# A change to a kernel

A Trainium2 kernel in raw Bass. Each change is traced through the code before it is run; then its result is given, and at the end why.

## The inputs

From the reference program:

~~~python
D_MODEL = 1024
BATCH = 1
SEQ = 512
DEPTH = 2
GRID_W = 64
CTX_LEN = 256
N_MIXERS = 2
EXPAND = 2
D_BRANCH = EXPAND * D_MODEL
FNET_GROUPS = 8
FNET_GROUP_DIM = D_BRANCH // FNET_GROUPS
RET_QK_DIM = 256
RET_HEADS = D_MODEL // RET_QK_DIM
RET_V_DIM = D_BRANCH // RET_HEADS
RET_CHUNK = 128
RET_IN_DIM = 2 * RET_HEADS * RET_QK_DIM + 2 * D_BRANCH
ROPE_BASE = 10000.0
EPS = 1e-6
N_FNET_LAYERS = (DEPTH + 1) // 2
N_RET_LAYERS = DEPTH // 2
kernel_name = 'hybrid_fnet_retention_dit_trunk'
_drawn_inputs = setup_inputs
def setup_inputs(seed: int = 0) -> dict:
    key = jax.random.key(seed)
    ks = jax.random.split(key, 16)
    f32 = jnp.float32
    nrm = lambda k, s: jax.random.normal(k, s, f32)
    return {
        'x': nrm(ks[0], (BATCH, SEQ, D_MODEL)),
        'c': nrm(ks[1], (BATCH, D_MODEL)),
        'ctx': nrm(ks[2], (BATCH, CTX_LEN, D_MODEL)),
        'c_ctx': nrm(ks[3], (D_MODEL,)),
        'norm_g': 1.0 + 0.02 * nrm(ks[4], (DEPTH, D_MODEL)),
        'ada_w': nrm(ks[5], (DEPTH, D_MODEL, 3 * D_MODEL)) * (0.5 * D_MODEL ** -0.5),
        'ada_b': 0.01 * nrm(ks[6], (DEPTH, 3 * D_MODEL)),
        'fnet_w_in': nrm(ks[7], (N_FNET_LAYERS, D_MODEL, 2 * D_BRANCH)) * D_MODEL ** -0.5,
        'fnet_w_out': nrm(ks[8], (N_FNET_LAYERS, D_BRANCH, D_MODEL)) * D_BRANCH ** -0.5,
        'ret_w_in': nrm(ks[9], (N_RET_LAYERS, D_MODEL, RET_IN_DIM)) * D_MODEL ** -0.5,
        'ret_w_out': nrm(ks[10], (N_RET_LAYERS, D_BRANCH, D_MODEL)) * D_BRANCH ** -0.5,
        'ret_decay': (-5.0 - jnp.arange(RET_HEADS, dtype=f32))[None, None, :]
                     + 0.1 * nrm(ks[11], (N_RET_LAYERS, 2, RET_HEADS)),
        'final_g': 1.0 + 0.02 * nrm(ks[12], (D_MODEL,)),
    }
def setup_inputs(seed=0):
    import zlib
    import numpy as np
    out = dict(_drawn_inputs(seed))
    spreads = {}
    factors = {'norm_g': 6.865, 'ada_b': 4.977, 'final_g': 2.888}
    for name, (base, spread) in spreads.items():
        noise = np.random.default_rng([zlib.crc32(name.encode()), seed]).standard_normal(out[name].shape)
        drawn = base * np.exp(spread * noise) if base else spread * noise
        out[name] = __import__('jax').numpy.asarray(drawn.astype(out[name].dtype))
    for name, factor in factors.items():
        out[name] = (out[name] * factor).astype(out[name].dtype)
    return out
~~~

## The kernel

This version passes the check below. Parts that the changes do not touch are left out, as marked.

~~~python
from contextlib import ExitStack
import numpy as np
import concourse.bass as bass
from concourse import mybir
F32 = mybir.dt.float32
F32R = mybir.dt.float32r
I32 = mybir.dt.int32
ALU = mybir.AluOpType
ACT = mybir.ActivationFunctionType
P = 128
D = 1024
KT = D // P
LAT, CTX = 512, 256
TOK = LAT + CTX
TT = TOK // P
DB = 2048
FT = DB // P
GROUPS, GDIM = 8, 256
HEADS, QK, DV = 4, 256, 512
# ... lines 20 to 22 left out
HALF = LAT // 2 + 1
CHALF = CTX // 2 + 1
NF = HALF + CHALF
NB = HALF + 1
WCOLS = GDIM + 2
SLOT = 1024
SLOT_ADA0 = 2
SLOT_U = SLOT_ADA0 + 16
SLOT_Z = SLOT_U + 2 * (GROUPS - 1)
Z_PER = 6
SLOT_OUT0 = SLOT_Z + Z_PER * GROUPS
SLOT_HEAD = SLOT_OUT0 + 2 * KT
HEAD_PER = 12
SLOT_OUT1 = SLOT_HEAD + HEAD_PER * HEADS
# ... lines 37 to 43 stand in the diff
PHASES = {
    "start": (0, 3, 0, (0, 0, 0)),
    "u": (SLOT_U, 2, 0, (6, 6, 6)),
    "z": (SLOT_Z, 3, 2, (13, 13, 6)),
    "out0": (SLOT_OUT0, 2, 0, (29, 29, 22)),
    "head": (SLOT_HEAD, 3, 2, (37, 37, 22)),
    "out1": (SLOT_OUT1, 2, 0, (53, 53, 38)),
}
def raw_at(phase, n):
    _, bufs, first, before = PHASES[phase]
    buf = (n + first) % bufs
# ... lines 55 to 57 left out
def dft_tables():
    p = np.arange(P)[:, None, None]
    def phase(tiles, cols, n):
        rows = p + P * np.arange(tiles)[None, :, None]
        return 2 * np.pi * ((rows * np.asarray(cols)[None, None, :]) % n) / n
# ... lines 63 to 65 left out
    lat_cos = np.cos(phase(4, np.arange(NB), LAT)) / np.sqrt(LAT)
# ... lines 67 to 81 left out
FEAT_COLS = 2 * WCOLS
TABLE_COLS = FEAT_COLS + 4 * NB + 4 * (LAT // 2) + 2 * CTX
def build(nc, x_lat, x_ctx, x_rows, small_in, decay_in, stream, tables_in, rope_in, out):
    ctx = ExitStack()
    with ctx:
# ... lines 87 to 90 left out
        ring = sb("ring", [P, 2, 2, SLOT], F32R)
        hreg = sb("hreg", [P, 4 * KT * NF], F32R)
# ... lines 93 to 95 left out
        xreg = sb("xreg", [P, 2 * KT * NF])
# ... lines 97 to 106 left out
        eps = sb("eps", [P, 1])
        dk = sb("dk", [P, 10, 8])
# ... lines 109 to 119 left out
        xl, xc = xreg[:, 0:KT * LAT], xreg[:, KT * LAT:KT * TOK]
# ... lines 121 to 136 left out
        hf = [[hreg[:, (2 * part + kind) * KT * NF:(2 * part + kind + 1) * KT * NF].rearrange(
            "p (k n) -> p k n", k=KT) for kind in range(2)] for part in range(2)]
# ... lines 139 to 141 left out
        y3 = xreg[:, :].rearrange("p (g n) -> p g n", g=GROUPS)
        tables = [wreg[:, TABLE_COLS * i:TABLE_COLS * (i + 1)] for i in range(2)]
# ... lines 144 to 149 left out
        for _ in range(2):
            feat.append(take(2, WCOLS))
            lat_cos.append(take(4, NB))
            lat_sin.append(take(4, LAT // 2))
            ctx_tab.append(take(2, CTX))
        assert at[0] == 2 * TABLE_COLS
# ... lines 156 to 158 left out
        rows = dist[0:4, 0:512]
# ... lines 160 to 163 left out
        def g0(kk, part):
            r = wreg if kk < 8 else hreg
            o = (kk % 8) * 2 * TOK + part * TOK
# ... lines 167 to 171 left out
        def g1(kk, part):
            r = hreg if kk < 12 else wreg
            o = (kk % 12) * 2 * LAT + part * LAT
# ... lines 175 to 190 left out
        log_g = dk[:, 9, :]
        neg_lb = dk[:, 8, 4:8]
        s_small, s_decay, s_feat = sem("small_in"), sem("decay_in"), sem("feat_in")
        s_tok = sem("token_tables_in")
# ... lines 195 to 203 left out
        tab_hi, tab_lo = sem("table_hi_done"), sem("table_lo_done")
# ... lines 205 to 220 left out
        ghi, glo = sem("g_hi_done"), sem("g_lo_done")
# ... lines 222 to 225 left out
        warm, pool_step = sem("root_table_loaded"), sem("gpsimd_step")
# ... lines 227 to 229 left out
        z1_done, vhi, vlo = sem("z1_done"), sem("v_hi_done"), sem("v_lo_done")
# ... lines 231 to 241 left out
        def _(sp):
# ... lines 243 to 248 left out
            sp.dma_start(dk[:, 0, :], decay_in.partition_broadcast(P)).then_inc(s_decay, 16)
            sp.dma_start(xreg[:, 0:FEAT_COLS], tables_in[:, 0:FEAT_COLS]).then_inc(s_feat, 16)
# ... lines 251 to 254 left out
            sp.dma_start(xreg[:, FEAT_COLS:TABLE_COLS],
                         tables_in[:, FEAT_COLS:TABLE_COLS]).then_inc(s_tok, 16)
# ... lines 257 to 267 left out
            with sp.Fori(0, HEADS) as h:
# ... lines 269 to 283 left out
        def _(pool):
# ... lines 285 to 289 left out
            def decay_first():
                d = [dk[:, i, :] for i in range(10)]
# ... lines 292 to 310 left out
            def decay_second():
                d = [dk[:, i, :] for i in range(10)]
# ... lines 313 to 327 left out
                tt(log_g, d[7], d[6], ALU.add)
                ts(dk[:, 8, :], log_g, -1.0, 0.0, ALU.mult, ALU.add)
            pool.memset(ones[:, :], 1.0).then_inc(ones_set, 1)
            pool.memset(ident4[:, :], 0.0).then_inc(ident4_set, 1)
            pool.wait_ge(ident4_set, 1)
            pool.affine_select(out=ident4[:, :], in_=ident4[:, :], compare_op=ALU.not_equal,
                               fill=1.0, base=0, pattern=[[-1, 4]],
# ... lines 335 to 340 stand in the diff
            pool.dma_start(tmp_t[:, :, LAT:TOK],
                           x_ctx.rearrange("p (k t) -> p k t", k=KT)).then_inc(s_xt, 16)
            def nyquist_weights(g):
                pool.wait_ge(wf_lo, KT * g + KT)
                for part in range(2):
                    pool.tensor_copy(nyq_w[part][:, :, g:g + 1],
                                     f32(wf[part][:, :, GDIM:GDIM + 1])).then_inc(nyq_copied, 1)
# ... lines 348 to 365 left out
            def gate_group(p):
                for half in range(2):
                    pool.wait_ge(z_done, 4 * p + (2 * half + 2 + 8))
                    if half:
# ... lines 370 to 374 left out
                    f = 2 * p + half
                    o, n = NF * half, NF * (1 - half)
# ... lines 377 to 417 left out
            def head(h, first):
                if not first:
# ... lines 420 to 426 left out
                if not first:
# ... lines 428 to 430 left out
            with pool.Fori(1, HEADS) as h:
                head(h, False)
            norm_head(HEADS - 1)
            gate_head(HEADS - 1)
# ... lines 435 to 440 left out
        def _(act):
            def hi(phase, n, t, i=0, per=0):
                buf, landed = raw_at(phase, n)
                act.wait_ge(s_raw[buf], raw_step(phase, per) * i + landed if per else landed)
                for a in range(2):
                    c = slice(a * SLOT // 2, (a + 1) * SLOT // 2)
                    act.wait_ge(slot_done, 2 * t + (a + 1 - 4 + DONE0))
                    act.activation(ring[:, n % 2, 0, c], raw[:, buf, c], ACT.Copy).then_inc(hi_done, 1)
            def wf_hi_tiles(g, s):
                for r in range(4 * s, 4 * s + 4):
                    act.wait_ge(wf_mm, KT * g + r + 1)
                    act.activation(wf[0][:, r, :], bank(4 + r % 4, WCOLS), ACT.Copy).then_inc(wf_hi, 1)
# ... lines 453 to 455 left out
            act.activation(tables[0][:, 0:FEAT_COLS], xreg[:, 0:FEAT_COLS],
                           ACT.Copy).then_inc(tab_hi, 1)
            hi("start", 0, 0)
            hi("start", 1, 1)
            def x_root(t):
# ... lines 461 to 466 left out
                act.activation(tok_rstd[:, t:t + 1], tok_ss[:, t:t + 1], ACT.Sqrt, scale=1.0 / D,
                               bias=eps[:, :]).then_inc(tok_root, 1)
            def x_hi(t):
                act.wait_ge(tok_rstd_done, t + 1)
                act.activation(xs[0][:, t, :], x_tok[:, t, :], ACT.Copy,
                               scale=tok_rstd[:, t:t + 1]).then_inc(xs_hi, 1)
            act.wait_ge(eps_set, 1)
            x_root(0)
            x_root(1)
            wf_hi_tiles(0, 0)
            wf_hi_tiles(0, 1)
            for t in range(TT):
# ... lines 479 to 487 stand in the diff
                act.wait_ge(dft_done, k + 1)
                b = bank(2 * (k % 2) + 1)
                for dst, src, n in ((NF, 0, HALF - 2), (HALF, LAT // 2, CHALF),
                                    (NF + HALF - 2, LAT // 2 + CHALF, CHALF - 2)):
                    act.activation(xf[:, k, dst:dst + n], b[:, src:src + n],
                                   ACT.Copy).then_inc(sine_out, 1)
# ... lines 494 to 501 left out
            for k in range(KT):
                for v, kind, a, src, n in TRANSFORM_PARTS:
                    act.activation(hf[0][kind][:, k, a:a + n], xf[:, k, src:src + n], ACT.Copy,
                                   scale=amul[:, 0, k, v:v + 1]).then_inc(hf_hi, 1)
            def copy_q(g):
                act.wait_ge(u_done, g + 1)
                act.wait_ge(ds_done, 2 * g + 2)
                act.activation(q_f, bank(1, NF), ACT.Copy).then_inc(q_copied, 1)
            act.sem_inc(z_done, 8)
            act.wait_ge(rest_done, 1)
            act.activation(dk[:, 7, :], dk[:, 7, :], ACT.Ln).then_inc(ln_done, 1)
# ... lines 513 to 521 left out
            act.activation(rstd0, banks[:, 2 * 512:2 * 512 + TOK], ACT.Copy).then_inc(rstd_row, 1)
# ... lines 523 to 527 left out
            for k in range(KT):
                act.wait_ge(h_made, 2 * k + 2)
                act.activation(h_hi[:, k, :], tmp_t[:, k, :], ACT.Copy).then_inc(hhi_done, 1)
            def g_hi(kk):
                act.wait_ge(gated, 8 * (kk // 2) + 8)
                act.activation(g0(kk, 0), gate0[:, kk, :], ACT.Copy).then_inc(ghi, 1)
            def gates(jj, q, split=None, last=False):
# ... lines 535 to 540 left out
                for half in range(2):
                    for a, b, src in ((0, LAT, bank(3 * q + half)),
                                      (LAT, TOK, bank(3 * q + 2, CTX, CTX * half))):
                        act.activation(one(gate0[:, :, a:b], 2 * j + half), src,
                                       ACT.Silu).then_inc(z_done, 1)
                if split is not None:
                    act.wait_ge(gated, 8 * split + 8)
                    for half in range(2):
                        act.activation(g0_hi_at(2 * split + half), one(gate0, 2 * split + half),
                                       ACT.Copy).then_inc(ghi, 1)
            gates(0, 0)
            gates(0, 1)
            with act.Fori(1, 3) as jj:
                gates(jj, 0, 2 * jj - 2)
                gates(jj, 1, 2 * jj - 1)
            gates(3, 0)
            gates(3, 1, last=True)
# ... lines 558 to 565 left out
            def x1_tile(m, q):
                for v, (a, b, x) in enumerate(((0, LAT, x3), (LAT, TOK, xc3))):
# ... lines 568 to 570 left out
                    act.activation(one(tmp_t[:, :, a:b], m), one(x, m), ACT.Copy,
# ... lines 572 to 574 left out
            x1_tile(0, 0)
            x1_tile(1, 1)
            with act.Fori(1, 3) as jj:
                for q in range(2):
                    hi("out0", 4 + 2 * q + 2 - 4, 4 * jj + (SLOT_OUT0 + 2 * q + 2), jj, 4)
                    hi("out0", 4 + 2 * q + 3 - 4, 4 * jj + (SLOT_OUT0 + 2 * q + 3), jj, 4)
                    x1_tile(2 * jj + q, q)
# ... lines 582 to 590 stand in the diff
                act.activation(rstd_t[:, a:b], banks[:, a:b], ACT.Sqrt, scale=1.0 / D,
                               bias=eps[:, :]).then_inc(root_done, 1)
            def h1_hi(k, v, a, b):
                if v == 0 and k not in (2, 5):
                    act.wait_ge(t_vec, [0, 1, 3, 4, 6, 7].index(k) + 1)
                else:
                    act.wait_ge(t_pool, (2, 5).index(k) + 1 if v == 0 else k + 3)
# ... lines 598 to 612 left out
            def o_root(h):
                act.wait_ge(oss, h + 1)
                act.activation(head_rstd, bank(6), ACT.Sqrt, scale=1.0 / DV,
                               bias=eps[:, :]).then_inc(oroot, 1)
            def g1_hi(kk):
                if kk >= 12:
                    act.wait_ge(ogated, kk + 1)
                act.activation(g1(kk, 0), gate1[:, kk, :], ACT.Copy).then_inc(ghi, 1)
            def head(h, first=False, last=False):
                def used(s):
                    if last and s + 2 >= HEAD_PER:
                        hi("out1", s + 2 - HEAD_PER, SLOT_OUT1 + s + 2 - HEAD_PER)
                    else:
                        hi("head", s + 2, HEAD_PER * h + (SLOT_HEAD + s + 2), h, HEAD_PER)
                def turned_hi(n, dst):
                    for i in range(2):
                        act.wait_ge(summed, 4 * h + 2 * n + i + 1)
                        act.activation(dst[:, i, 0:LAT], turn[2 * i],
                                       ACT.Copy).then_inc(qkhi, 1)
                def silu(i, b):
                    act.activation(one(gate1, 4 * h + i), bank(b), ACT.Silu).then_inc(z1_done, 1)
                used(0)
                if not first:
                    o_root(h - 1)
                used(1)
                turned_hi(0, q_s[0])
                used(2)
                used(3)
                silu(0, 7)
                silu(1, 6)
                used(4)
                used(5)
                act.activation(k_s[0][:, 0, LAT:TOK], bank(3, CTX), ACT.Copy).then_inc(qkhi, 1)
                act.activation(k_s[0][:, 1, LAT:TOK], bank(5, CTX), ACT.Copy).then_inc(qkhi, 1)
                turned_hi(1, k_s[0])
                used(6)
                silu(2, 7)
                used(7)
                act.wait_ge(expo_done, 5 * h + 2)
                act.activation(strip_ctx, strip_ctx, ACT.Exp).then_inc(exp_done, 1)
                act.activation(dexp[:, 0:640], dexp[:, 0:640], ACT.Exp).then_inc(exp_done, 1)
                used(8)
                act.wait_ge(expo_done, 5 * h + 5)
                act.activation(strip_lat, strip_lat, ACT.Exp).then_inc(exp_done, 1)
                used(9)
# ... lines 658 to 676 stand in the diff
                head(h)
# ... lines 678 to 683 stand in the diff
            for kk in range(12, FT):
                g1_hi(kk)
            hi("out1", 4, SLOT_OUT1 + 4)
            hi("out1", 5, SLOT_OUT1 + 5)
            def x2_sq(m, q):
                act.wait_ge(x1_done, m + (2 * KT + 1 + 4))
                act.wait_ge(acc_done, m + (2 * KT + 4))
# ... lines 691 to 701 left out
            for m in range(POOL_TILES):
                act.activation(tmp_t[:, m, 0:LAT], x3[:, m, :], ACT.Copy,
                               scale=g_final[:, m:m + 1]).then_inc(gained, 1)
            act.activation(dk[:, 1, 0:1], eps[:, :], ACT.Sqrt).then_inc(warm, 1)
            x2_sq(7, 1)
            act.wait_ge(sum_sq_done, 3)
            act.activation(rstd_t[:, 0:LAT], bank(0), ACT.Sqrt, scale=1.0 / D,
                           bias=eps[:, :]).then_inc(root_done, 1)
        @block.vector
        def _(dve):
# ... lines 712 to 716 left out
            def lo(phase, n, t):
                buf = raw_at(phase, n)[0]
                for a in range(2):
                    c = slice(a * SLOT // 2, (a + 1) * SLOT // 2)
                    dve.wait_ge(hi_done, 2 * t + (a + 1))
                    dve.tensor_tensor(ring[:, n % 2, 1, c], raw[:, buf, c],
                                      f32(ring[:, n % 2, 0, c]), ALU.subtract).then_inc(split_done, 1)
# ... lines 724 to 728 left out
            def table_lo(n, a, b):
                dve.wait_ge(tab_hi, n)
                dve.tensor_tensor(tables[1][:, a:b], xreg[:, a:b], f32(tables[0][:, a:b]),
                                  ALU.subtract).then_inc(tab_lo, 1)
            def copy_rows(c, used):
                dve.wait_ge(slot_done, 2 * used + (2 + DONE0))
                dve.wait_ge(rows_tr, c + 1)
                dve.tensor_copy(rows, bank(7, parts=4)).then_inc(rows_done, 1)
# ... lines 737 to 740 left out
            def columns(mod, first, n, biases):
                link(dve.tensor_tensor(mod, mod_t[:, first:first + n, 0:4:2],
                                       mod_t[:, first:first + n, 1:4:2], ALU.add))
# ... lines 744 to 755 left out
            dve.memset(eps[:, :], EPS).then_inc(eps_set, 1)
# ... lines 757 to 762 left out
            table_lo(1, 0, FEAT_COLS)
# ... lines 764 to 779 left out
            table_lo(2, FEAT_COLS, FEAT_COLS + 4 * NB)
            table_lo(3, FEAT_COLS + 4 * NB, TABLE_COLS)
# ... lines 782 to 784 left out
            dve.reciprocal(dk[:, 4, :], dk[:, 4, :]).then_inc(rest_done, 1)
# ... lines 786 to 812 left out
            for part in range(2):
                for zeros in (slice(0, HALF, HALF - 1), slice(HALF, NF, CHALF - 1)):
                    dve.tensor_scalar(hf[part][1][:, :, zeros], f32(xf[:, :, zeros]), 0.0, None,
# ... lines 816 to 854 left out
            def gates(jj, q, split=None, first=False, last=False):
# ... lines 856 to 863 left out
                if not first:
                    copy_mod(j + 3)
                if split is not None:
                    for half in range(2):
                        kk = 2 * split + half
# ... lines 869 to 871 left out
            gates(0, 0, first=True)
            gates(0, 1)
            with dve.Fori(1, 3) as jj:
                gates(jj, 0, 2 * jj - 2)
                gates(jj, 1, 2 * jj - 1)
            gates(3, 0)
            gates(3, 1, last=True)
# ... lines 879 to 898 left out
            def x1_tile(m, banks_lc, used):
                dve.wait_ge(slot_done, 2 * used + (2 + DONE0))
# ... lines 901 to 943 left out
            h1_norm(0)
            h1_norm(1)
            for k in range(KT):
                if k == 1:
                    dve.wait_ge(root_done, 2)
                    dve.reciprocal(rstd_t[:, LAT:TOK], rstd_t[:, LAT:TOK]).then_inc(rstd_done, 1)
                h1_norm(k + 2)
# ... lines 951 to 959 stand in the diff
                        dve.wait_ge(ogated, 4 * h + i - 1)
                    dve.tensor_tensor(p_f[:, i % 2, :], bank(2 + i), head_rstd,
                                      ALU.mult).then_inc(onorm, 1)
            def g1_lo(kk):
                dve.wait_ge(ghi, FT + kk + 1)
                dve.tensor_tensor(g1(kk, 1), gate1[:, kk, :], f32(g1(kk, 0)),
                                  ALU.subtract).then_inc(glo, 1)
            def head(h, first=False, last=False):
                lf, nlb = dk[:, 9, bass.ds(h, 1)], dk[:, 8, bass.ds(h + 4, 1)]
                def used(s):
                    if last and s + 2 >= HEAD_PER:
                        lo("out1", s + 2 - HEAD_PER, SLOT_OUT1 + s + 2 - HEAD_PER)
                    else:
                        lo("head", s + 2, HEAD_PER * h + (SLOT_HEAD + s + 2))
                def turns(n, a, b):
                    for dst, src, w in ((0, a, cos_t), (1, b, sin_t), (2, a, sin_t), (3, b, cos_t)):
                        dve.tensor_tensor(turn[dst], bank(src), w, ALU.mult).then_inc(turned, 1)
                def part_lo(n, dst, src):
                    dve.wait_ge(qkhi, 6 * h + n)
                    dve.tensor_tensor(dst[1], src, f32(dst[0]), ALU.subtract).then_inc(qklo, 1)
# ... lines 980 to 992 stand in the diff
                part_lo(3, both(k_s, 0, LAT, TOK), bank(3, CTX))
                dve.wait_ge(qklo, 6 * h + 2)
                turns(1, 2, 4)
                part_lo(4, both(k_s, 1, LAT, TOK), bank(5, CTX))
                part_lo(5, both(k_s, 0, 0, LAT), turn[0])
                part_lo(6, both(k_s, 1, 0, LAT), turn[2])
                used(6)
# ... lines 1000 to 1004 left out
                used(7)
# ... lines 1006 to 1013 left out
                used(8)
                dve.wait_ge(exp_done, 3 * h + 3)
                dve.scalar_tensor_tensor(out=strip_lat, in0=dist[:, 0:896], scalar=0.0, in1=strip_lat,
                                         op0=ALU.is_equal, op1=ALU.add).then_inc(strip_done, 1)
                used(9)
                used(10)
                for t in range(TT):
# ... lines 1021 to 1027 stand in the diff
                             strip_ctx[:, P * (5 - t):P * (5 - t) + LAT])
                    dve.wait_ge(score_done, 6 * h + t + 1)
                    if t >= 2:
                        dve.wait_ge(plo, 6 * h + t - 1)
                    dve.scalar_tensor_tensor(out=p_f[:, t % 2, :], in0=bank(6 + t % 2),
                                             scalar=QK ** -0.5, in1=strip, op0=ALU.mult,
                                             op1=ALU.mult).then_inc(pf_done, 1)
                if not first:
                    dve.wait_ge(ogated, 4 * h)
# ... lines 1037 to 1056 stand in the diff
            for kk in range(12, FT):
                g1_lo(kk)
            lo("out1", 4, SLOT_OUT1 + 4)
            lo("out1", 5, SLOT_OUT1 + 5)
            dve.wait_ge(ogated, FT)
            dve.memset(acc_t[:, 0:LAT], 0.0).then_inc(acc_done, 1)
            def x2_tile(m, b, used):
                dve.wait_ge(slot_done, 2 * used + (2 + DONE0))
# ... lines 1065 to 1096 left out
        def _(pe):
# ... lines 1098 to 1101 left out
            def split(t, half):
                pe.wait_ge(split_done, 2 * t + (half + 1 + SPLIT0))
            def part_of(par, col, n=P):
                return tuple(ring[:, par, part, col:col + n] for part in range(2))
            def h_part(k, a, b):
                return h_hi[:, k, a:b], h_lo[:, k, a:b]
            def project(par, t, chunks):
                for half in range(2):
                    split(t, half)
                    for k in range(4 * half, 4 * half + 4):
                        for a, b, o in chunks:
                            last = mm3(o, part_of(par, P * k), h_part(k, a, b), k == 0, k == KT - 1)
# ... lines 1114 to 1123 stand in the diff
                        for i, (a, b, o) in enumerate(chunks[tile]):
                            opens, closes = group_ends(shared, i, tile)
                            last = mm3(o, part_of(k // 4, 2 * P * (k % 4) + P * tile),
                                       h_part(k, a, b), k == 0 and opens, k == KT - 1 and closes)
                    if k % 2:
                        last.then_inc(slot_done, 1)
                    if k == KT // 2 and between is not None:
                        between()
            def both_chunks(lat, ctx_out):
                return (0, LAT, lat), (LAT, TOK, ctx_out)
            def transform_weights(g, t):
                for r in range(KT):
                    if r % 4 == 0:
                        split(t + r // 4, 0)
                        split(t + r // 4, 1)
                    if r >= 4:
                        pe.wait_ge(wf_lo, KT * g + (r - 3))
                    for d in range(2):
                        last = mm3(bank(4 + r % 4, WCOLS), part_of(r // 4, 512 * d + P * (r % 4)),
                                   (feat[0][:, d, :], feat[1][:, d, :]), d == 0, d == 1)
# ... lines 1144 to 1153 stand in the diff
                    if k == 0:
# ... lines 1155 to 1161 stand in the diff
                pe.wait_ge(rows_done, c + 2)
                pe.wait_ge(mod_copied, c + 1)
                pe.sem_inc(turning, 1)
                for i in range(4):
                    last = pe.transpose(bank(6, 4, 4 * i), rows[:, P * i:P * i + P], ident4[:, :])
                last.then_inc(rows_tr, 1)
            pe.sem_inc(slot_done, DONE0)
# ... lines 1169 to 1176 left out
            for k in range(KT):
# ... lines 1178 to 1183 left out
                for out, table, t0, n in ((bank(b, NB), lat_cos, 0, 4),
                                          (bank(b + 1, LAT // 2), lat_sin, 0, 4),
                                          (bank(b + 1, CTX, LAT // 2), ctx_tab, 4, 2)):
                    for t in range(n):
                        last = mm3(out, x_part(t0 + t), (table[0][:, t, :], table[1][:, t, :]),
                                   t == 0, t == n - 1)
                last.then_inc(dft_done, 1)
                if k % 2 == 0 and k > 0:
                    turn_rows(k // 2 - 1)
# ... lines 1193 to 1199 stand in the diff
                for k in range(KT):
                    pe.wait_ge(wf_lo, KT * g + (k + 1))
                    if first:
                        pe.wait_ge(hf_lo, 4 * k + 4)
                    for kind in range(2):
                        last = mm3(bank(kind, NF), tuple(w[:, k, P * kind:P * kind + P] for w in wf),
                                   (hf[0][kind][:, k, :], hf[1][kind][:, k, :]), k == 0, k == KT - 1)
# ... lines 1207 to 1210 left out
            fourier(0, first=True)
# ... lines 1212 to 1224 left out
            pe.wait_ge(rstd_row, 1)
            for k in range(KT):
                last = mm3(bank(2, NF, parts=GROUPS), (nyq_w[0][:, k, :], nyq_w[1][:, k, :]),
                           (hf[0][0][:, k, :], hf[1][0][:, k, :]), k == 0, k == KT - 1)
            last.then_inc(nyq_mm, 1)
            def gates(jj, q, first=False, ready=None):
                j = 2 * jj + q
# ... lines 1232 to 1242 stand in the diff
            pe.wait_ge(wf_lo, KT * GROUPS)
            gates(0, 1)
            with pe.Fori(1, 4) as jj:
                gates(jj, 0)
                gates(jj, 1)
            def out_pair(t, chunks, g, ready, between=None, shared=False):
                for kk in range(FT):
                    if kk % 2 == 0:
                        split(t + kk // 4, kk // 2 % 2)
                    pe.wait_ge(glo, ready + kk + 1)
                    for tile in range(2):
                        for i, (a, b, o) in enumerate(chunks[tile]):
                            opens, closes = group_ends(shared, i, tile)
# ... lines 1256 to 1260 left out
                    if kk == 3 and between is not None:
                        between()
            def out_tile(t, chunks, g):
                for kk in range(FT):
                    if kk % 4 == 0:
                        split(t + kk // 8, kk // 4 % 2)
                    for a, b, o in chunks:
# ... lines 1268 to 1272 left out
            out_pair(SLOT_OUT0, [both_chunks(bank(i), bank(2, CTX, CTX * i)) for i in range(2)],
                     g0, 0, between=lambda: turn_rows(CHUNKS - 1), shared=True)
# ... lines 1275 to 1291 left out
            def head(h, first=False):
                at = lambda s: HEAD_PER * h + (SLOT_HEAD + s)
                def lat(s, b):
                    project(s % 2, at(s), ((0, LAT, bank(b)),))
                def lat_pair(s, b0, b1, ready=None, between=None):
                    project_pair(at(s), [((0, LAT, bank(b0)),), ((0, LAT, bank(b1)),)], ready, between)
                if first:
                    pe.wait_ge(root_done, 2)
# ... lines 1300 to 1305 stand in the diff
                lat_pair(2, 7, 6)
                if first:
                    pe.wait_ge(hlo_done, 3 * KT)
                else:
                    pe.wait_ge(onorm, 4 * h)
                project_pair(at(4), [both_chunks(bank(2), bank(3, CTX)),
                                     both_chunks(bank(4), bank(5, CTX))])
                pe.wait_ge(z1_done, 4 * h + 1)
                lat(6, 7)
                pe.wait_ge(turned, 8 * h + 8)
                pe.wait_ge(qklo, 6 * h + 4)
                for s in range(7, 11):
                    for i in range(2):
                        split(at(s), i)
                        k = 2 * (s - 7) + i
                        for t in range(TT):
# ... lines 1322 to 1332 stand in the diff
                        last = mm3(bank(6 + t % 2),
                                   (k_s[0][:, i, P * t:P * t + P], k_s[1][:, i, P * t:P * t + P]),
                                   (q_s[0][:, i, :], q_s[1][:, i, :]), i == 0, i == 1)
                    last.then_inc(score_done, 1)
# ... lines 1337 to 1345 stand in the diff
                    for i in range(4):
                        last = mm3(bank(2 + i),
                                   (v_s[0][:, t, P * i:P * i + P], v_s[1][:, t, P * i:P * i + P]),
                                   (p_s[0][:, t % 2, :], p_s[1][:, t % 2, :]), t == 0, t == TT - 1)
                    last.then_inc(pv_done, 1)
                    if t + 2 < TT:
                        scores(t + 2)
            head(0, first=True)
# ... lines 1354 to 1359 stand in the diff
            pe.wait_ge(oroot, HEADS)
            for q in range(2):
                out_tile(SLOT_OUT1 + 4 + 2 * q, ((0, LAT, bank(7 - q)),), g1)
            with pe.Fori(2, 4) as jj:
                for q in range(2):
                    pe.wait_ge(x1_done, 2 * jj + (q + 2 * KT + 3))
                    out_tile(4 * jj + (SLOT_OUT1 + 2 * q), ((0, LAT, bank(7 - q)),), g1)
# ... lines 1367 to 1370 left out
def wide(w, first, k):
    return w[2 * P * k:2 * P * (k + 1), first:first + 512].reshape(2, P, 512).transpose(
        1, 0, 2).reshape(P, SLOT)
def pairs(w, rows, cols):
    part = w[rows][:, cols]
    return [part[4 * P * i:4 * P * (i + 1)].reshape(4, P, 2 * P).transpose(1, 0, 2).reshape(P, SLOT)
            for i in range(len(rows) // (4 * P))]
def weight_stream(ada_w, fnet_in, fnet_out, ret_in, ret_out):
    i = np.arange(P)
    all_rows = np.arange(D)
    feats = [np.concatenate([GDIM * g + i, GDIM * g + np.where(i == 0, P, GDIM - i)])
             for g in range(GROUPS)]
    def group(g):
        w = fnet_in[:, GDIM * g:GDIM * (g + 1)].T.reshape(2, P, 2, 512)
        return [w[:, :, s, :].transpose(1, 0, 2).reshape(P, SLOT) for s in range(2)]
    def ada(c):
        layer, first = c // 6, 512 * (c % 6)
        return [wide(ada_w[layer], first, k) for k in range(4)]
    slots = group(0)
    for c in range(4):
        slots += ada(c)
# ... lines 1392 to 1398 stand in the diff
        for m in range(2, KT):
            for half in range(2):
                found.append(mtile(w[D * half:D * half + D], P * m + i))
        return found
    slots += output(fnet_out[order])
    quarter = QK // 4
    x1 = np.concatenate([np.arange(quarter), 2 * quarter + np.arange(quarter)])
    for h in range(HEADS):
        halves = np.concatenate([QK * h + x1, QK * h + x1 + quarter])
        z0 = 2 * D + DB + DV * h
        q = pairs(ret_in, all_rows, halves)
        k = pairs(ret_in, all_rows, D + halves)
        v = [wide(ret_in, 2 * D + DV * h, n) for n in range(4)]
        z01 = pairs(ret_in, all_rows, z0 + np.arange(2 * P))
        z23 = [mtile(ret_in, z0 + P * n + i) for n in (2, 3)]
        slots += q + z01 + k + z23[0:1] + v + z23[1:2]
    slots += output(ret_out)
    assert len(slots) == SLOTS
    return np.stack(slots)
# ... lines 1418 to 1447 left out
~~~

## The check

Each version is built for the chip and then run in the instruction-level simulator with its race detector on. The run must end, and the outputs must be finite and agree with the reference within bounds. A version can fail by a data race, a semaphore race, a deadlock, NaN or inf, wrong values, a read of memory that it has not written, or a refusal by the build. The simulator fills memory that was never written with NaN and refuses most reads of bytes that still belong to an earlier tile.

## Change 1, to the kernel above

~~~diff
--- before.py
+++ after.py
@@ -37,7 +37,7 @@
 SLOTS = SLOT_OUT1 + 2 * KT
 RAW_BUFS = 3
 CHUNKS = 4 + GROUPS
-V_BANK = (2, 3, 4, 5, 0, 1)
+V_BANK = (0, 2, 3, 4, 5, 1)
 POOL_TILES = 3
 DONE0 = 4
 SPLIT0 = 6
@@ -335,6 +335,10 @@
                                channel_multiplier=1).then_inc(ident4_set, 1)
             pool.wait_ge(s_decay, 16)
             decay_first()
+            pool.wait_ge(tab_hi, 1)
+            pool.wait_ge(s_tok, 16)
+            for a, b in ((FEAT_COLS, FEAT_COLS + 4 * NB), (FEAT_COLS + 4 * NB, TABLE_COLS)):
+                pool.tensor_copy(tables[0][:, a:b], xreg[:, a:b]).then_inc(tab_hi, 1)
             pool.wait_ge(xs_lo, TT)
             pool.dma_start(tmp_t[:, :, 0:LAT],
                            x_lat.rearrange("p (k t) -> p k t", k=KT)).then_inc(s_xt, 16)
@@ -479,9 +483,6 @@
                 if t >= 1 and t + 1 < TT:
                     x_root(t + 1)
                 x_hi(t)
-            act.wait_ge(s_tok, 16)
-            for a, b in ((FEAT_COLS, FEAT_COLS + 4 * NB), (FEAT_COLS + 4 * NB, TABLE_COLS)):
-                act.activation(tables[0][:, a:b], xreg[:, a:b], ACT.Copy).then_inc(tab_hi, 1)
             hi("start", 2, 2)
             hi("start", 3, 3)
             for k in range(KT):
@@ -582,9 +583,9 @@
             hi("out0", 14, SLOT_OUT0 + 14)
             hi("out0", 15, SLOT_OUT0 + 15)
             x1_tile(6, 0)
+            act.activation(dk[:, 1, 0:1], eps[:, :], ACT.Sqrt).then_inc(warm, 1)
             hi("head", 0, SLOT_HEAD)
             hi("head", 1, SLOT_HEAD + 1)
-            act.activation(dk[:, 1, 0:1], eps[:, :], ACT.Sqrt).then_inc(warm, 1)
             x1_tile(7, 1)
             def root(n, a, b):
                 act.wait_ge(sum_sq_done, n + 1)
@@ -658,19 +659,20 @@
                 used(10)
                 for t in range(TT):
                     act.activation(v_s[0][:, t, :], bank(V_BANK[t]), ACT.Copy).then_inc(vhi, 1)
-                used(11)
-                silu(3, 7)
                 if last:
                     act.wait_ge(ogated, 12)
                 for t in range(TT):
+                    if t == 2:
+                        used(11)
+                        silu(3, 0)
                     act.wait_ge(pf_done, 6 * h + t + 1)
                     if t >= 2:
                         act.wait_ge(pv_done, 6 * h + t - 1)
                     act.activation(p_s[0][:, t % 2, :], p_f[:, t % 2, :],
                                    ACT.Copy).then_inc(phi, 1)
-                    if last:
-                        g1_hi(2 * t)
-                        g1_hi(2 * t + 1)
+                    if last and t >= 2:
+                        g1_hi(2 * t - 4)
+                        g1_hi(2 * t - 3)
             head(0, first=True)
             with act.Fori(1, HEADS - 1) as h:
                 o_squares(h - 1)
@@ -678,6 +680,8 @@
             o_squares(HEADS - 2)
             head(HEADS - 1, last=True)
             o_squares(HEADS - 1)
+            for kk in range(8, 12):
+                g1_hi(kk)
             o_root(HEADS - 1)
             hi("out1", 2, SLOT_OUT1 + 2)
             hi("out1", 3, SLOT_OUT1 + 3)
@@ -951,9 +955,10 @@
                 h1_low(k, 0, 0, LAT)
             for k in range(KT):
                 h1_low(k, 1, LAT, TOK)
-            def o_norm(h):
+            def o_rstd(h):
                 dve.wait_ge(oroot, h + 1)
                 dve.reciprocal(head_rstd, head_rstd).then_inc(orstd, 1)
+            def o_norm(h):
                 dve.wait_ge(orstd, h + 1)
                 for i in range(4):
                     if i >= 2:
@@ -980,13 +985,15 @@
                 def both(t, i, a, b):
                     return t[0][:, i, a:b], t[1][:, i, a:b]
                 used(0)
+                if not first:
+                    o_rstd(h - 1)
                 used(1)
                 turns(0, 0, 1)
                 part_lo(1, both(q_s, 0, 0, LAT), turn[0])
                 part_lo(2, both(q_s, 1, 0, LAT), turn[2])
-                used(2)
                 if not first:
                     o_norm(h - 1)
+                used(2)
                 used(3)
                 used(4)
                 used(5)
@@ -1021,7 +1028,6 @@
                     dve.wait_ge(vhi, 6 * h + t + 1)
                     dve.tensor_tensor(v_s[1][:, t, :], bank(V_BANK[t]), f32(v_s[0][:, t, :]),
                                       ALU.subtract).then_inc(vlo, 1)
-                used(11)
                 dve.wait_ge(strip_done, 2 * h + 2)
                 def decayed(t):
                     strip = (strip_lat[:, 384 - P * t:384 - P * t + LAT] if t < 4 else
@@ -1037,20 +1043,25 @@
                 decayed(0)
                 decayed(1)
                 for t in range(TT):
+                    if t == 2:
+                        used(11)
                     if t >= 2:
                         decayed(t)
                     dve.wait_ge(phi, 6 * h + t + 1)
                     dve.tensor_tensor(p_s[1][:, t % 2, :], p_f[:, t % 2, :], f32(p_s[0][:, t % 2, :]),
                                       ALU.subtract).then_inc(plo, 1)
-                    if last:
-                        g1_lo(2 * t)
-                        g1_lo(2 * t + 1)
+                    if last and t >= 2:
+                        g1_lo(2 * t - 4)
+                        g1_lo(2 * t - 3)
             dve.wait_ge(s_rope, 16)
             dve.wait_ge(dist_set, 1)
             head(0, first=True)
             with dve.Fori(1, HEADS - 1) as h:
                 head(h)
             head(HEADS - 1, last=True)
+            for kk in range(8, 12):
+                g1_lo(kk)
+            o_rstd(HEADS - 1)
             o_norm(HEADS - 1)
             lo("out1", 2, SLOT_OUT1 + 2)
             lo("out1", 3, SLOT_OUT1 + 3)
@@ -1114,10 +1125,12 @@
                     last.then_inc(slot_done, 1)
             def group_ends(shared, i, tile):
                 return (not shared or i == 0 or tile == 0), (not shared or i == 0 or tile == 1)
-            def project_pair(t, chunks, ready=None, between=None, shared=False):
+            def project_pair(t, chunks, ready=None, between=None, shared=False, middle=None):
                 for k in range(KT):
+                    if k == 4 and middle is not None:
+                        middle()
                     if k % 2 == 0:
-                        split(t + k // 4, k // 2 % 2)
+                        split(t + k // 4 * (1 if middle is None else 3), k // 2 % 2)
                     if ready is not None:
                         pe.wait_ge(hlo_done, ready + k + 1)
                     for tile in range(2):
@@ -1144,10 +1157,7 @@
                     last.then_inc(wf_mm, 1)
                     if r % 4 == 3:
                         pe.sem_inc(slot_done, 2)
-            def ada(c, t, first_par=0):
-                for q in range(4):
-                    ada_slot(c, q, t + q)
-            def ada_slot(c, q, t):
+            def ada_slot(c, q, t, par):
                 for half in range(2):
                     split(t, half)
                     k = 2 * q + half
@@ -1155,7 +1165,7 @@
                         pe.wait_ge(rows_done, c + 1)
                     for part in range(2):
                         last = pe.matmul(bank(7, parts=4), cond[:, k, :],
-                                         ring[:, q % 2, part, 512 * half:512 * half + 512],
+                                         ring[:, par, part, 512 * half:512 * half + 512],
                                          start=k == 0 and part == 0, stop=k == KT - 1 and part == 1)
                     last.then_inc(slot_done, 1)
             def turn_rows(c):
@@ -1193,7 +1203,7 @@
                 if k == 0:
                     pe.wait_ge(wf_lo, KT)
                 for q in range(2):
-                    ada_slot(k // 2, 2 * (k % 2) + q, SLOT_ADA0 + 2 * k + q)
+                    ada_slot(k // 2, 2 * (k % 2) + q, SLOT_ADA0 + 2 * k + q, q)
             turn_rows(3)
             def fourier(g, first=False):
                 pe.wait_ge(ds_done, 2 * g + 2)
@@ -1232,11 +1242,15 @@
                 t = Z_PER * j + SLOT_Z
                 pe.wait_ge(z_done, 4 * j + 4)
                 lat, ctx_out = (3 * q, 3 * q + 1), 3 * q + 2
+                def adaln_half():
+                    if not first:
+                        turn_rows(j + 3)
+                    ada_slot(j + 4, 0, t + 1, 1)
+                    ada_slot(j + 4, 1, t + 2, 0)
                 project_pair(t, [both_chunks(bank(lat[i]), bank(ctx_out, CTX, CTX * i))
-                                 for i in range(2)], ready, shared=True)
-                if not first:
-                    turn_rows(j + 3)
-                ada(j + 4, t + 2)
+                                 for i in range(2)], ready, shared=True, middle=adaln_half)
+                ada_slot(j + 4, 2, t + 4, 0)
+                ada_slot(j + 4, 3, t + 5, 1)
             pe.wait_ge(ds_done, 2 * GROUPS + 2)
             pe.wait_ge(nyq_vec, 1)
             gates(0, 0, first=True, ready=0)
@@ -1300,6 +1314,7 @@
                     lat_pair(0, 0, 1, KT)
                 else:
                     pe.wait_ge(vlo, 6 * h)
+                    pe.wait_ge(z1_done, 4 * h)
                     pe.wait_ge(pf_done, 6 * h)
                     lat_pair(0, 0, 1, between=lambda: o_sum(h - 1))
                     pe.wait_ge(oroot, h)
@@ -1322,11 +1337,9 @@
                             last = mm3(bank(V_BANK[t]), h_part(k, P * t, P * t + P),
                                        part_of(s % 2, DV * i, DV), k == 0, k == KT - 1)
                         last.then_inc(slot_done, 1)
-                pe.wait_ge(z1_done, 4 * h + 3)
-                lat(11, 7)
                 def scores(t):
                     if t < 2:
-                        pe.wait_ge(z1_done, 4 * h + 2 * t + 2)
+                        pe.wait_ge(z1_done, 4 * h + t + 2)
                     else:
                         pe.wait_ge(pf_done, 6 * h + t - 1)
                     for i in range(2):
@@ -1337,9 +1350,11 @@
                 pe.wait_ge(qklo, 6 * h + 6)
                 scores(0)
                 scores(1)
+                pe.wait_ge(vlo, 6 * h + 1)
+                lat(11, 0)
                 for t in range(TT):
                     if t == 0:
-                        pe.wait_ge(vlo, 6 * h + 4)
+                        pe.wait_ge(vlo, 6 * h + 5)
                     else:
                         pe.wait_ge(vlo, 6 * h + t + 1)
                     pe.wait_ge(plo, 6 * h + t + 1)
@@ -1354,6 +1369,7 @@
             with pe.Fori(1, HEADS) as h:
                 head(h)
             pe.wait_ge(vlo, 6 * HEADS)
+            pe.wait_ge(z1_done, 4 * HEADS)
             pe.wait_ge(pf_done, 6 * HEADS)
             out_pair(SLOT_OUT1, [((0, LAT, bank(i)),) for i in range(2)], g1, FT,
                      between=lambda: o_sum(HEADS - 1))
@@ -1392,7 +1408,8 @@
     for g in range(1, GROUPS):
         slots += group(g)
     for g in range(GROUPS):
-        slots += pairs(fnet_in, all_rows, DB + feats[g]) + ada(4 + g)
+        gates, rows = pairs(fnet_in, all_rows, DB + feats[g]), ada(4 + g)
+        slots += gates[0:1] + rows[0:2] + gates[1:2] + rows[2:4]
     order = np.concatenate(feats)
     def output(w):
         found = pairs(w, np.arange(DB), np.arange(2 * P))
~~~

### Trace

1. The diff, in order.
- `V_BANK` becomes (0,2,3,4,5,1).
- Pool takes two table copies xreg to `tables[0]` and two `tab_hi` increments; ACT loses them and its `s_tok` wait.
- The ACT warming Sqrt on `dk[:, 1, 0:1]` moves before two `hi` calls.
- ACT head: `used(11)` and `silu(3, 0)` move to t == 2; `g1_hi` shifts by two trips, tiles 8 to 11 move after `o_squares(3)`.
- DVE: `o_norm` splits into `o_rstd` and `o_norm`, both earlier; `used(11)` moves to t == 2; `g1_lo` shifts alike.
- PE: gate projection is interleaved with ada slots; `ada` is dropped; `ada_slot` takes a parity. Slot 11 goes to bank 0 after scores(1); waits on `z1_done` and `vlo` change.
- The weight stream order changes.

2. `tab_hi`. Could Pool's increments satisfy `table_lo(1, ...)` early? Pool first runs `pool.wait_ge(tab_hi, 1)`, and ACT's feature copy is the only source of 1. Pool then gives 2 and 3, and Pool's eight-deep queue is strict FIFO per the Trainium skill's advanced-details and PSUM pages. DVE waits for 2 and 3 before subtracting the same column ranges. Both operands are SBUF, legal for Pool, which already copies f32 data into `nyq_w`. Neither copy reads partitions that another Pool core wrote: the source arrives by DMA under `s_tok`.

3. Can the copies close a cycle? Pool runs `decay_first`, then waits for `s_tok`, issued by SP. DVE reaches `rest_done` only after `table_lo(3)`, so `decay_first` must not need `rest_done`; its body (lines 292 to 310) is left out. Later xf writes on ACT wait for `dft_done`, whose matmuls consume both table parts, which follow Pool's reads. The printed chain is closed.

4. The stream in gates. SLOT_Z = 2+16+14 = 32, so t = 32+6j is even. Host order: gates0, rows0, rows1, gates1, rows2, rows3. PE order for j = 0: k = 0..3 on slot 32 (par 0); `ada_slot` 33 par 1; 34 par 0; k = 4..7 with `split(t + k // 4 * 3)` = 35, `part_of(k // 4)` = par 1; 36 par 0; 37 par 1. For j = 3, t = 50: 50/0, 51/1, 52/0, 53/1, 54/0, 55/1. For j = 7, t = 74: the same parities through 79. Each slot gives two `slot_done` increments in order: k = 1,3; two per ada slot; k = 5,7. Contents, parity and counts agree.

5. Does ACT still read the gate banks after they close? Closing moves from slot t+1 to t+3. Lines 535 to 540 are left out, yet after the Silu loop the printed body has no `hi`, so all six ring fills per gate pair sit before Silu. The sixth fill is slot t+5 at the least, and `2 * t + (a + 1 - 4 + DONE0)` makes it wait for slot t+3 complete. A two-slot lookahead only waits longer. Silu reads closed banks.

6. Transposes inside open groups. `turn_rows(j+3)` writes bank 6, ada writes bank 7, the open groups are in banks 0-2 or 3-5. `first_mm` clears one bank only, by the Trainium skill's PSUM page. It waits for `rows_done` j+5 and `mod_copied` j+4, whose producers come in gates j-1 on DVE or earlier and need no later PE slot. `ada_slot(j+4, 0)` needs `rows_done` j+5, already passed. The order closes without a cycle.

7. V banks. Tiles 0..5 go to 0,2,3,4,5,1. PE begins them after `turned` 8h+8 and `qklo` 6h+4, so q banks 0,1 and k banks 2..5 are drained. Slot 11 writes bank 0 after `pe.wait_ge(vlo, 6 * h + 1)`: tile 0 is copied and its low part is formed. PV at t = 0 starts banks 2..5 after `vlo` 6h+5, covering tiles 0..4. Tile 5 in bank 1 is awaited by t = 5 with 6h+6.

8. Scores. Bank 6 was read by silu(1), bank 7 by silu(2). scores(0) waits for `z1_done` 4h+2 and scores(1) for 4h+3. Values at h = 0: 2 and 3; h = 3: 14 and 15. Silu(3) no longer uses bank 7, so the lower threshold is the exact one.

9. `silu(3, 0)` has no wait of its own. `used(11)` just before fills slot 13, whose second half waits 2*13+2 = 28 relative to the head, equal to slot 11 complete (2*12+4). PE runs `lat(11, 0)` before PV t = 0, needing slot 11 split (by `used(9)`) and `vlo` 6h+1, both before the t loop. ACT at t = 2 therefore proceeds. DVE at t = 2 waits for that `hi_done`; ACT reaches it after `phi` 6h+2, which needs `pf_done` 6h+2 from `decayed(1)`, already issued. No circle there.

10. Bank 0 reuse. Next head writes it in `lat_pair(0, 0, 1)` after the new `z1_done` 4h; the final `out_pair` waits 4*HEADS = 16. Both follow silu(3).

11. `g1_hi` overwrites hreg. g1 tiles 0..11 take 12*1024 = 12288 of the 4*8*386 = 12352 columns, where h appears to live (its definition is left out). Does slot 11 still read h? In the last head the first `g1_hi` comes at t = 2 after `used(11)`, so slot 11 is complete. Tiles run 0..7 for t = 2..5, then 8..11, then 12..15: `ghi` values FT+kk+1 stay in order, and DVE uses the same order. Had the old t = 0 trips stayed, h would be overwritten; the shift removes that.

12. Tail: `out_pair` needs `glo` FT+4 before `o_sum(3)`; tiles 0..7 are in hand by then. ACT does squares, g1 8..11, then `o_root`; DVE does lo 8..11, then `o_rstd`, `o_norm`. No later step feeds an earlier one.

13. DVE reorder. `o_rstd(h-1)` waits `oroot` h; ACT gives it after `used(0)`, from `o_sum` at PE k = 4, which needs slots 0 and 1 only. `o_norm` now precedes `used(2)`: PE's `lat_pair(2, 7, 6)` needs slots 2,3, split by `used(0)` and `used(1)`. `turns(0)` and its low parts still precede the normalisation, and `turns(1)` still follows it, so Pool sees the same order. `orstd` stays before each head_rstd read.

14. ACT's `ogated` 12 now precedes slot 11's silu. Pool's gating of head 2 needs `onorm` 12, given early in head 3; head 2's silus were all done before. The moved warm Sqrt still sits between x1_tile(6) and x1_tile(7), and writes a dk row the printed later readers (rows 8, 9) do not use.

15. The riskiest new access is bank 0 for slot 11; it is closed by `pe.wait_ge(vlo, 6 * h + 1)`, `used(11)` and `pe.wait_ge(z1_done, 4 * h)`. No fault follows from the printed lines; residual doubt lies in left-out aliases and in Pool's rounding to float32r, on which the Trainium skill does not say. The forecast is that the check passes.

Verdict before the run: it passes the check (chance of passing: 80 in 100).

### Result

The version passed the check.

## Why change 1 passed

A near version failed with a data race:

~~~text
RaceCondition: Single-core race (core 0)
WRITE(hreg) without proper synchronization with prior op READ(hreg) which is PE instruction #4670, but this WRITE is only synchronized with PE instructions through #4661.
Prior Instruction I-7892 :  PE Matmult out=[dt.float32@banks_set:[[4096, 128], [1, 512]]] in=[dt.float32r@hreg_set:[[12352, 128], [1, 512]], dt.float32r@ring_set+3072:[[4096, 128], [1, 128]]] start_tensor_calc=False stop_tensor_calc=False tile_size=(128, 128) tile_position=(0, 0) 
[cut]
~~~

From that version to this one (the hunks that bear on the fault; 8 others are left out):

~~~diff
--- before.py
+++ after.py
@@ -670,7 +671,7 @@
                     act.activation(p_s[0][:, t % 2, :], p_f[:, t % 2, :],
                                    ACT.Copy).then_inc(phi, 1)
-                    if last:
-                        g1_hi(2 * t)
-                        g1_hi(2 * t + 1)
+                    if last and t >= 2:
+                        g1_hi(2 * t - 4)
+                        g1_hi(2 * t - 3)
             head(0, first=True)
             with act.Fori(1, HEADS - 1) as h:
@@ -680,4 +681,6 @@
             head(HEADS - 1, last=True)
             o_squares(HEADS - 1)
+            for kk in range(8, 12):
+                g1_hi(kk)
             o_root(HEADS - 1)
             hi("out1", 2, SLOT_OUT1 + 2)
@@ -1048,7 +1051,7 @@
                     dve.tensor_tensor(p_s[1][:, t % 2, :], p_f[:, t % 2, :], f32(p_s[0][:, t % 2, :]),
                                       ALU.subtract).then_inc(plo, 1)
-                    if last:
-                        g1_lo(2 * t)
-                        g1_lo(2 * t + 1)
+                    if last and t >= 2:
+                        g1_lo(2 * t - 4)
+                        g1_lo(2 * t - 3)
             dve.wait_ge(s_rope, 16)
             dve.wait_ge(dist_set, 1)
@@ -1057,4 +1060,6 @@
                 head(h)
             head(HEADS - 1, last=True)
+            for kk in range(8, 12):
+                g1_lo(kk)
             o_rstd(HEADS - 1)
             o_norm(HEADS - 1)
~~~

The easiest place to break is the last head, where `g1_hi` and `g1_lo` reuse hreg. `g1` puts tiles 0 to 11 there, 12 * 1024 = 12288 of 12352 columns, and the message shows PE still reading hreg as its 512-column moving operand. The change puts `lat(11, 0)` after `scores(1)` and `used(11)` at t == 2, so at t = 0 and 1 ACT has no wait that covers slot 11. In the passing version the first `g1_hi` follows `used(11)`. That call runs `hi("out1", 1, SLOT_OUT1 + 1)`, whose second `slot_done` wait needs both increments of slot 11. `g1_lo` follows `ghi`.

The near version ran `g1_hi(2 * t)` from t = 0. Its message names a WRITE to hreg against PE matmul #4670, with ordering only through #4661. `ring_set+3072` is parity 1, second part, column 0, so the read is likely k = 0 of slot 11 in the last head. If `mm3` emits three matmuls, #4661 ends `scores(0)`, six belong to `scores(1)`, and #4670 is the third of slot 11. The writer is likely `g1_hi(0)`; the message does not name it.

The deciding rule is the message's: a compute engine's write must be synchronised with every prior read of those bytes by another engine. In the original kernel `used(11)` stood before the loop and protected the early trips.

The trace in hindsight. The forecast was right. Step 11 decided it: it placed the first `g1_hi` after `used(11)` and said that with the old t = 0 trips "h would be overwritten", which is what the near version's run reported. Step 9's count holds: 2*13+2 = 28 equals 4+24, slot 11 complete. Step 15 ranked bank 0 as riskiest, while the near version's fault was in hreg. Steps 3, 5 and 6 rested on left-out lines (`decay_first`, the ACT gate fills, `copy_mod`). Step 11 inferred the layout of h, and the message confirms both the hreg read and the row of 12352. The pass settles the doubts about deadlock and float32r rounding for the simulator only; a run on a chip is not run.

To carry over. When a projection is moved later in a kernel, check every buffer it reads for a later tenant, and check that each early write by that tenant still follows a wait that covers the moved matmuls.
